# A change to a kernel

A Trainium2 kernel in Tile for eight cores. Each change is traced through the code before it is run; then its result is given, and at the end why.

## The inputs

From the reference program:

~~~python
D_MODEL = 2048
BATCH = 1
SEQ = 256
DEPTH = 1
CHUNK = 64
D_MIX = D_MODEL
D_LRU = D_MIX // 2
N_LRU_HEADS = 8
LRU_HEAD_DIM = D_LRU // N_LRU_HEADS
D_SC = D_MIX - D_LRU
N_SC_GROUPS = 16
SC_GROUP_DIM = D_SC // N_SC_GROUPS
LRU_CONV_W = 4
SC_CONV_W = 3
RG_C = 8.0
D_FF = 5632
EPS = 1e-6
D_IN = 2 * D_LRU + 3 * D_SC
kernel_name = "hybrid_rglru_shortconv_macaron_block"
_drawn_inputs = setup_float32
def setup_float32(seed: int = 0) -> dict:
    key = jax.random.key(0)
    ks = jax.random.split(key, 32)
    f32 = jnp.float32
    def nrm(k, shape, fan_in):
        return jax.random.normal(k, shape, f32) * (fan_in ** -0.5)
    def gain(k, shape):
        return 1.0 + 0.05 * jax.random.normal(k, shape, f32)
    L = DEPTH
    u = jax.random.uniform(ks[20], (L, D_LRU), f32, 0.9, 0.999)
    a0 = u ** (1.0 / RG_C)
    lam = jnp.log(a0) - jnp.log1p(-a0)
    return {
        "x": jax.random.normal(ks[0], (BATCH, SEQ, D_MODEL), f32),
        "ffn1_pre_g": gain(ks[1], (L, D_MODEL)),
        "ffn1_w_gate": nrm(ks[2], (L, D_MODEL, D_FF), D_MODEL),
        "ffn1_w_up": nrm(ks[3], (L, D_MODEL, D_FF), D_MODEL),
        "ffn1_w_down": nrm(ks[4], (L, D_FF, D_MODEL), D_FF),
        "ffn1_post_g": gain(ks[5], (L, D_MODEL)),
        "mix_pre_g": gain(ks[6], (L, D_MODEL)),
        "w_in": nrm(ks[7], (L, D_MODEL, D_IN), D_MODEL),
        "lru_conv_w": nrm(ks[8], (L, LRU_CONV_W, D_LRU), LRU_CONV_W),
        "lru_conv_b": 0.01 * jax.random.normal(ks[9], (L, D_LRU), f32),
        "lru_w_r": nrm(ks[10], (L, N_LRU_HEADS, LRU_HEAD_DIM, LRU_HEAD_DIM), LRU_HEAD_DIM),
        "lru_b_r": 0.01 * jax.random.normal(ks[11], (L, N_LRU_HEADS, LRU_HEAD_DIM), f32),
        "lru_w_i": nrm(ks[12], (L, N_LRU_HEADS, LRU_HEAD_DIM, LRU_HEAD_DIM), LRU_HEAD_DIM),
        "lru_b_i": 0.01 * jax.random.normal(ks[13], (L, N_LRU_HEADS, LRU_HEAD_DIM), f32),
        "lru_lambda": lam,
        "sc_conv_w": nrm(ks[14], (L, SC_CONV_W, D_SC), SC_CONV_W),
        "w_out": nrm(ks[15], (L, D_MIX, D_MODEL), D_MIX),
        "mix_post_g": gain(ks[16], (L, D_MODEL)),
        "ffn2_pre_g": gain(ks[17], (L, D_MODEL)),
        "ffn2_w_gate": nrm(ks[18], (L, D_MODEL, D_FF), D_MODEL),
        "ffn2_w_up": nrm(ks[19], (L, D_MODEL, D_FF), D_MODEL),
        "ffn2_w_down": nrm(ks[21], (L, D_FF, D_MODEL), D_FF),
        "ffn2_post_g": gain(ks[22], (L, D_MODEL)),
    }
def setup_float32(seed=0):
    import zlib
    import numpy as np
    out = dict(_drawn_inputs(seed))
    spreads = {}
    factors = {'lru_conv_b': 3.309, 'lru_b_r': 64.0, 'lru_b_i': 52.549, 'ffn2_post_g': 3.577}
    for name, (base, spread) in spreads.items():
        noise = np.random.default_rng([zlib.crc32(name.encode()), seed]).standard_normal(out[name].shape)
        drawn = base * np.exp(spread * noise) if base else spread * noise
        out[name] = __import__('jax').numpy.asarray(drawn.astype(out[name].dtype))
    for name, factor in factors.items():
        out[name] = (out[name] * factor).astype(out[name].dtype)
    return out
def setup_inputs():
    return {k: jnp.asarray(v).astype(jnp.bfloat16) for k, v in setup_float32(0).items()}
~~~

## The kernel

This version passes the check below.

~~~python
import concourse.tile as tile
import concourse.bass as bass
from concourse import mybir
from concourse.masks import make_identity
BF = mybir.dt.bfloat16
F32 = mybir.dt.float32
I32 = mybir.dt.int32
AX = ("core_a", "core_b", "hbm")
A = mybir.ActivationFunctionType
ALU = mybir.AluOpType
EPS = 1e-6
D = 2048
def input_shard_spec():
    spec = {}
    for f in ("ffn1", "ffn2"):
        spec[f + "_w_gate"] = (None, None, AX)
        spec[f + "_w_up"] = (None, None, AX)
        spec[f + "_w_down"] = (None, AX, None)
    spec["lru_conv_w"] = (None, None, AX)
    spec["lru_conv_b"] = (None, AX)
    spec["lru_w_r"] = (None, AX, None, None)
    spec["lru_w_i"] = (None, AX, None, None)
    spec["lru_b_r"] = (None, AX, None)
    spec["lru_b_i"] = (None, AX, None)
    spec["lru_lambda"] = (None, AX)
    spec["sc_conv_w"] = (None, None, AX)
    return spec
S = 0.41275518 ** 0.5
C1 = -1.32509287 / S
C0 = 1.91231805
MAGIC = 1597200000.0
def kernel(tc, ins, outs):
    nc = tc.nc
    pid = nc.partition_id()
    G = [list(range(8))]
    with (
        tc.sbuf_pool(name="w", bufs=1) as wp,
        tc.sbuf_pool(name="c", bufs=1) as cp,
        tc.sbuf_pool(name="s4", bufs=6) as sp4,
        tc.sbuf_pool(name="t", bufs=2) as tp,
        tc.sbuf_pool(name="big", bufs=1) as big,
        tc.psum_pool(name="ps", bufs=8) as pp,
    ):
        def bank(dtype=F32, n=512):
            return pp.tile([128, n], dtype, name="bank", tag="bank")
        def T(name, shape, dtype=F32):
            return tp.tile(shape, dtype, name=name)
        def rsqrt(x, out, name, n):
            y = T("rq_y" + name, [128, n])
            t = T("rq_t" + name, [128, n])
            nc.vector.tensor_scalar(y[:].bitcast(I32), x.bitcast(I32), -0.5, MAGIC, ALU.mult, ALU.add)
            nc.vector.scalar_tensor_tensor(t[:], y[:], S, y[:], ALU.mult, ALU.mult)
            nc.vector.tensor_tensor(t[:], t[:], x, ALU.mult)
            nc.vector.scalar_tensor_tensor(t[:], t[:], C1, t[:], ALU.add, ALU.mult)
            nc.vector.scalar_tensor_tensor(out, t[:], C0, y[:], ALU.add, ALU.mult)
        onesb = cp.tile([128, 128], BF, name="onesb")
        nc.vector.memset(onesb[:], 1.0)
        pre = cp.tile([128, 2], F32, name="pre")
        nc.scalar.activation(pre[:, 0:1], onesb[:, 0:1], A.Silu)
        warm = bank()
        for _ in range(20):
            nc.tensor.matmul(warm[:, 0:128], onesb[:], onesb[:], start=True, stop=True)
        xh = [sp4.tile([128, D], BF, name=f"xh{h}", tag="s4") for h in range(2)]
        xsrc = ins["x"][0]
        for h in range(2):
            for j in range(2):
                nc.sync.dma_start(out=xh[h][:, 1024 * j:1024 * j + 1024], in_=xsrc[128 * h:128 * h + 128, 1024 * j:1024 * j + 1024])
        grow = cp.tile([16, 128], BF, name="grow")
        nc.scalar.dma_start(out=grow[:], in_=ins["ffn1_pre_g"][0].rearrange("(a b) -> a b", b=128))
        idf = cp.tile([128, 128], F32, name="idf")
        make_identity(nc, idf[:])
        idb = cp.tile([128, 128], BF, name="idb")
        nc.vector.tensor_copy(idb[:], idf[:])
        prow_b = cp.tile([80, 128], BF, name="prow_b")
        nc.gpsimd.memset(prow_b[:], 0.0)
        q = nc.gpsimd
        for i, n in enumerate(("ffn1_post_g", "mix_pre_g", "mix_post_g", "ffn2_pre_g")):
            q.dma_start(out=prow_b[16 * i:16 * i + 16, :], in_=ins[n][0].rearrange("(a b) -> a b", b=128))
        q.dma_start(out=prow_b[64:68, :], in_=ins["lru_conv_w"][0])
        q.dma_start(out=prow_b[68:69, :], in_=ins["lru_conv_b"][:, :])
        q.dma_start(out=prow_b[69:70, :], in_=ins["lru_b_r"][0])
        q.dma_start(out=prow_b[70:71, :], in_=ins["lru_b_i"][0])
        q.dma_start(out=prow_b[71:72, :], in_=ins["lru_lambda"][:, :])
        q.dma_start(out=prow_b[72:75, :], in_=ins["sc_conv_w"][0])
        gprow = cp.tile([8, 256], BF, name="gprow")
        q.dma_start(out=gprow[:], in_=ins["ffn2_post_g"][0].rearrange("(c n) -> c n", n=256))
        flow = []
        def wdma(out, in_, depth):
            i = nc.sync.dma_start(out=out, in_=in_)
            if depth and len(flow) >= depth:
                tc.add_manual_dep(i.ins, flow[-depth].ins.name, mybir.DependencyInfo(mybir.DependencyClass.Sync, mybir.DependencyReason.DATA), reason="short DMA queue")
            flow.append(i)
        wgu = wp.tile([128, 16, 1408], BF, name="wgu")
        wdn = wp.tile([128, 6, D], BF, name="wdn")
        nc.gpsimd.memset(wdn[0:64, 0, :], 0.0)
        def load_gu(f, lo, hi, step, depth=None):
            g = ins[f + "_w_gate"][0].rearrange("(k p) n -> p k n", p=128)
            u = ins[f + "_w_up"][0].rearrange("(k p) n -> p k n", p=128)
            for k in range(lo, hi, step):
                wdma(wgu[:, k:k + step, 0:704], g[:, k:k + step, :], depth)
                wdma(wgu[:, k:k + step, 704:1408], u[:, k:k + step, :], depth)
        def load_dn(f, depth=None):
            s = ins[f + "_w_down"][0]
            wdma(wdn[64:128, 0, :], s[0:64, :], depth)
            m = s[64:704, :].rearrange("(k p) n -> p k n", p=128)
            for c in range(4):
                for a, b in ((0, 3), (3, 5)):
                    wdma(wdn[:, 1 + a:1 + b, 512 * c:512 * c + 512], m[:, a:b, 512 * c:512 * c + 512], depth)
        load_gu("ffn1", 0, 4, 1)
        xo = [sp4.tile([16, D], BF, name=f"xo{h}", tag="s4") for h in range(2)]
        for h in range(2):
            nc.sync.dma_start(out=xo[h][:], in_=xsrc[bass.ds(pid * 16 + 128 * h, 16), :])
        load_gu("ffn1", 4, 16, 1)
        load_dn("ffn1")
        win = cp.tile([128, 16, 5, 128], BF, name="win")
        wi = ins["w_in"][0].rearrange("(k p) (s n) -> p k s n", p=128, s=5)
        wri = cp.tile([128, 2, 128], BF, name="wri")
        nc.sync.dma_start(out=wri[:, 0, :], in_=ins["lru_w_r"][0, 0])
        nc.sync.dma_start(out=wri[:, 1, :], in_=ins["lru_w_i"][0, 0])
        for s in (0, 1, 3, 4, 2):
            for a, b in ((0, 6), (6, 11), (11, 16)):
                wdma(win[:, a:b, s, :], wi[:, a:b, s, bass.ds(pid * 128, 128)], 3)
        wout = cp.tile([128, 2, D], BF, name="wout")
        for c in range(2):
            for a in range(2):
                wdma(wout[:, a, 1024 * c:1024 * c + 1024], ins["w_out"][0][bass.ds(pid * 128 + 1024 * a, 128), 1024 * c:1024 * c + 1024], 3)
        sel = cp.tile([128, 16], BF, name="sel")
        with nc.allow_low_precision("0/1 matrix"):
            nc.vector.tensor_reduce(out=sel[:], in_=idf[:].rearrange("p (r t) -> p t r", r=8), axis=mybir.AxisListType.X, op=ALU.add)
        onesd = cp.tile([128, 128], BF, name="onesd")
        nc.gpsimd.memset(onesd[:], 1.0 / D)
        onesf = cp.tile([128, 128], F32, name="onesf")
        nc.gpsimd.memset(onesf[:], 1.0)
        epsm = cp.tile([128, 128], F32, name="epsm")
        nc.gpsimd.memset(epsm[:], EPS / 128)
        hids = [cp.tile([128, 6, 128], BF, name=f"hid{h}") for h in range(2)]
        for h in range(2):
            nc.gpsimd.memset(hids[h][0:64, 0, :], 0.0)
        rec = [cp.tile([128, D], BF, name=f"rec{h}") for h in range(2)]
        ev = [cp.tile([128, 8, 16, 16], BF, name=f"ev{h}") for h in range(2)]
        rbx = [cp.tile([128, 8, 16], F32, name=f"rbx{h}") for h in range(2)]
        recf = [t[:].rearrange("p (r n) -> p r n", r=8) for t in rec]
        evf = [t[:].rearrange("p r a t -> p r (a t)") for t in ev]
        shared = [t[:] for t in rec + ev + rbx]
        with tc.collective(replica_groups=G, shared_outs=shared, sems=36) as cc, tc.manual_schedule(engines={mybir.EngineType.PE, mybir.EngineType.Pool, mybir.EngineType.Activation}):
            sems = list(cc.sems)
            def bcast(dst, src, **kw):
                s = sems.pop(0)
                n = cc.remote_dma_broadcast_einops(dst, src, remote_sem=s, **kw)
                cc.wait_inc(s, n, acquire=[dst])
            def mm(out, l, r, st, sp_):
                nc.tensor.matmul(out, l, r, start=st, stop=sp_)
            g1pre = cp.tile([128, 16], F32, name="g1pre")
            uT0 = [cp.tile([128, 16, 128], BF, name=f"uT0{h}") for h in range(2)]
            hT = [cp.tile([128, 16, 16], F32, name=f"hT{h}") for h in range(2)]
            hg = [cp.tile([128, 16, 16], F32, name=f"hg{h}") for h in range(2)]
            pg_ = bank(BF, 1024)
            nc.tensor.transpose(pg_[:, 0:16], grow[:], idb[0:16, 0:16])
            nc.vector.tensor_copy(g1pre[:], pg_[:, 0:16])
            for h in range(2):
                db0 = 0
                for gi, n in enumerate((4, 3, 4, 2, 3)):
                    pt = bank(BF, 1024)
                    for i in range(n):
                        nc.tensor.transpose(pt[:, 128 * i:128 * i + 128], xh[h][:, 128 * (db0 + i):128 * (db0 + i) + 128], idb[:])
                    if gi % 2 == 0:
                        nc.vector.tensor_tensor(uT0[h][:, db0:db0 + n, :], pt[:, 0:128 * n].rearrange("p (a b) -> p a b", a=n), g1pre[:, db0:db0 + n].unsqueeze(2).to_broadcast([128, n, 128]), ALU.mult)
                    else:
                        for i in range(n):
                            nc.scalar.activation(uT0[h][:, db0 + i, :], pt[:, 128 * i:128 * i + 128], A.Copy, scale=g1pre[:, db0 + i:db0 + i + 1])
                    db0 += n
            rb0 = [cp.tile([128, 128], F32, name=f"rb0{h}") for h in range(2)]
            def x_rstd(h):
                junk = sp4.tile([128, D], BF, name="junk", tag="s4")
                ss = T("ss", [128, 2])
                rs = T("rs0", [128, 1])
                nc.scalar.activation(junk[:], xh[h][:], A.Square, accum_out=ss[:, 0:1])
                nc.vector.tensor_scalar(ss[:, 1:2], ss[:, 0:1], 1.0 / D, EPS, ALU.mult, ALU.add)
                rsqrt(ss[:, 1:2], rs[:], "1", 1)
                dg = T("dg", [128, 128])
                nc.vector.tensor_scalar(dg[:], idf[:], rs[:], None, ALU.mult)
                def f():
                    b = bank()
                    mm(b[:, 0:128], onesf[:], dg[:], True, True)
                    nc.vector.tensor_copy(rb0[h][:], b[:, 0:128])
                return f
            pT = cp.tile([128, 80], F32, name="pT")
            g1post, gmpre, gmpost, g2pre = [pT[:, 16 * i:16 * i + 16] for i in range(4)]
            sp = cp.tile([128, 8], F32, name="sp")
            c4, n4 = sp[:, 1:2], sp[:, 2:3]
            gpg = cp.tile([128, 2, 16], F32, name="gpg")
            dcw = cp.tile([128, 10, 128], BF, name="dcw")
            e16 = cp.tile([128, 16], F32, name="e16")
            bd = cp.tile([128, 128], F32, name="bd")
            rep = cp.tile([8, 16, 8], BF, name="rep")
            gpf = cp.tile([128, 256], F32, name="gpf")
            def params():
                pb = bank(BF, 1024)
                nc.tensor.transpose(pb[:, 0:80], prow_b[:], idb[0:80, 0:80])
                nc.vector.tensor_copy(pT[:], pb[:, 0:80])
                nc.vector.tensor_scalar(g1post, g1post, 0.5, None, ALU.mult)
                nc.vector.tensor_tensor(gpg[:, 0, :], g1post, gmpre, ALU.mult)
                nc.vector.tensor_tensor(gpg[:, 1, :], gmpost, g2pre, ALU.mult)
                nc.scalar.activation(sp[:, 0:1], pT[:, 71:72], A.Softplus, scale=-1.0)
                nc.scalar.activation(sp[:, 3:4], sp[:, 0:1], A.Silu)
                nc.vector.tensor_scalar(sp[:, 1:2], sp[:, 0:1], -4.0, None, ALU.mult)
                nc.vector.tensor_scalar(sp[:, 2:3], sp[:, 0:1], 4.0, None, ALU.mult)
                for j, col in enumerate((64, 65, 66, 67, 68, 69, 70, 72, 73, 74)):
                    nc.vector.tensor_scalar(dcw[:, j, :], idf[:], pT[:, col:col + 1], None, ALU.mult)
                nc.vector.tensor_reduce(out=e16[:], in_=idf[:].rearrange("p (t c) -> p t c", c=8), axis=mybir.AxisListType.X, op=ALU.add)
                nc.vector.tensor_scalar(bd[:].rearrange("p (t c) -> p t c", c=8), e16[:].unsqueeze(2).to_broadcast([128, 16, 8]), 1.0 / D, None, ALU.mult)
                nc.vector.tensor_copy(rep[:], idf[0:8, 0:8].unsqueeze(1).to_broadcast([8, 16, 8]))
                b = bank()
                mm(b[:, 0:256], rep[:].rearrange("k t c -> k (t c)"), gprow[:], True, True)
                nc.vector.tensor_scalar(gpf[:], b[:, 0:256], 0.5, None, ALU.mult)
            def res_x(h):
                px = bank()
                for db in range(16):
                    mm(px[:, 16 * db:16 * db + 16], xo[h][:, 128 * db:128 * db + 128], idb[0:16, 0:16], True, True)
                nc.vector.tensor_copy(hT[h][:], px[:, 0:256].rearrange("p (a b) -> p a b", a=16))
                nc.gpsimd.tensor_tensor(hg[h][:], hT[h][:], gmpre.unsqueeze(2).to_broadcast([128, 16, 16]), ALU.mult)
            class Mix:
                def __init__(self):
                    self.ev = []
                def add(self, t, fn):
                    self.ev.append((t, fn))
                    self.ev.sort(key=lambda e: e[0])
                def due(self):
                    while self.ev and self.ev[0][0] <= 0:
                        self.ev.pop(0)[1]()
                def run(self, fill):
                    for cost, fn in fill:
                        self.due()
                        fn()
                        self.ev = [(t - cost, f) for t, f in self.ev]
                def need(self, e, attr):
                    while not getattr(e, attr):
                        self.wait(max(0.0, self.ev[0][0]))
                def wait(self, dt):
                    self.ev = [(t - dt, f) for t, f in self.ev]
                    self.due()
                def flush(self):
                    while self.ev:
                        self.wait(self.ev[0][0])
            mix = Mix()
            def spin(n):
                b = bank()
                for _ in range(n):
                    mm(b[:, 0:128], onesb[:], onesb[:], True, True)
            class GU:
                def __init__(self, mov, rb, hid):
                    self.mov, self.rb, self.hid, self.b, self.k = mov, rb, hid, None, 0
                def one(self, i, k, first, last):
                    if self.b is None:
                        self.b = [bank() for _ in range(3)]
                    mm(self.b[i // 4][:, 128 * (i % 4):128 * (i % 4) + 128], wgu[:, k, 128 * i:128 * i + 128], self.mov(k), first, last)
                TAIL = 4
                def step(self):
                    k = self.k
                    if k < 16 - self.TAIL:
                        self.k += 1
                        mix.run([(0.066, lambda i=i: self.one(i, k, k == 0 and i % 4 == 0, False)) for i in range(11)])
                        return
                    self.k = 16
                    self.begin()
                    for i in range(11):
                        mix.run([(0.066, lambda k=k: self.one(i, k, False, k == 15 and i in (3, 7, 10))) for k in range(16 - self.TAIL, 16)])
                        if i in (3, 7, 10):
                            self.finish(i)
                def begin(self):
                    self.gm = big.tile([128, 6, 128], F32, name="gm")
                    self.sil = big.tile([128, 6, 128], F32, name="sil")
                def finish(self, i):
                    b = [x[:].rearrange("p (a n) -> p a n", a=4) for x in self.b]
                    gm, sil, hid = self.gm, self.sil, self.hid
                    rb = lambda n, lo=0: self.rb[lo:128].unsqueeze(1).to_broadcast([128 - lo, n, 128])
                    if i == 3:
                        nc.vector.tensor_tensor(gm[:, 0:4, :], b[0], rb(4), ALU.mult)
                        nc.scalar.activation(sil[64:128, 0:4, :], gm[0:64, 0:4, :], A.Silu)
                        nc.scalar.activation(sil[0:64, 1:5, :], gm[64:128, 0:4, :], A.Silu)
                    elif i == 7:
                        nc.vector.tensor_tensor(gm[:, 4:6, :], b[1][:, 0:2, :], rb(2), ALU.mult)
                        nc.vector.tensor_tensor(hid[64:128, 0, :], sil[64:128, 0, :], gm[64:128, 5, :], ALU.mult)
                        nc.scalar.activation(sil[64:128, 4:6, :], gm[0:64, 4:6, :], A.Silu)
                        nc.scalar.activation(sil[0:64, 5, :], gm[64:128, 4, :], A.Silu)
                        nc.vector.tensor_tensor(sil[:, 1:3, :], sil[:, 1:3, :], rb(2), ALU.mult)
                        nc.vector.tensor_tensor(hid[:, 1:3, :], sil[:, 1:3, :], b[1][:, 2:4, :], ALU.mult)
                        nc.vector.tensor_tensor(sil[:, 3:6, :], sil[:, 3:6, :], rb(3), ALU.mult)
                    else:
                        nc.vector.tensor_tensor(hid[:, 3:6, :], sil[:, 3:6, :], b[2][:, 0:3, :], ALU.mult)
            def down_block(c, lhs, w, part, after, split=False, act=(0, 1, 2, 3)):
                b = [None]
                n = len(lhs)
                def cols(v):
                    if split:
                        return v.rearrange("p (c n) -> p c n", n=256)[:, 4 * (c % 2):4 * (c % 2) + 4, 128 * (c // 2):128 * (c // 2) + 128]
                    return v[:, 512 * c:512 * c + 512]
                def ps(v):
                    return v.rearrange("p (c n) -> p c n", n=128) if split else v
                def f(i):
                    if i == 0:
                        b[0] = bank()
                    mm(ps(b[0][:]), lhs[i][0](), cols(w[:, lhs[i][1], :]), i == 0, i == n - 1)
                    if i == n - 1:
                        if c not in act:
                            nc.vector.tensor_copy(cols(part[:]), ps(b[0][:]))
                        else:
                            nc.scalar.copy(cols(part[:]), ps(b[0][:]))
                        after(c)
                mix.run([(0.263, lambda i=i: f(i)) for i in range(n)])
            def ffn_lhs(gu):
                return [((lambda k=k: gu.hid[:, k, :]), k) for k in range(6)]
            class Exchange:
                def __init__(self, s, gpost, gpre, gpg, offs):
                    self.offs = offs
                    self.s, self.h, self.gpost, self.gpre, self.gpg = s, s % 2, gpost, gpre, gpg
                    self.part = sp4.tile([128, D], BF, name="part", tag="s4")
                    self.red_b = None
                    self.sent_u = self.sent_r = False
                def piece(self, c):
                    h = self.h
                    bcast(rec[h][:, 512 * c:512 * c + 512], self.part[:, 512 * c:512 * c + 512], rearrange="R (S t) c -> S (R t) c")
                    if self.offs:
                        mix.add(self.offs[c // 3], lambda: self.red(c))
                def red(self, c):
                    h = self.h
                    if c == 0:
                        self.red_b = bank()
                    for i in range(4):
                        db = 4 * c + i
                        mm(self.red_b[:, 16 * db:16 * db + 16], rec[h][:, 128 * db:128 * db + 128], sel[:], True, True)
                    if c == 3:
                      with tc.high_priority():
                        r = self.red_b[:, 0:256]
                        r3 = r.rearrange("p (a t) -> p a t", a=16)
                        self.sq = T("sq", [128, 16, 16], BF)
                        nc.scalar.activation(self.sq[:].rearrange("p a t -> p (a t)"), r, A.Square)
                        self.rgg = T("rgg", [128, 16, 16])
                        nc.vector.tensor_tensor(self.rgg[:], r3, self.gpg.unsqueeze(2).to_broadcast([128, 16, 16]), ALU.mult)
                        self.rg = T("rg", [128, 16, 16])
                        nc.vector.tensor_tensor(self.rg[:], r3, self.gpost.unsqueeze(2).to_broadcast([128, 16, 16]), ALU.mult)
                        if self.offs:
                            mix.add(self.offs[2], self.stat1)
                def rstd(self, sq, out):
                    b = bank()
                    mm(b[:, 0:16], epsm[:], onesf[:, 0:16], True, False)
                    for a in range(16):
                        mm(b[:, 0:16], onesd[:], sq[:, a, :], False, a == 15)
                    rsqrt(b[:, 0:16], out, "16", 16)
                def stat1(self):
                    with tc.high_priority():
                        self.stat1_()
                    self.sent_u = True
                    if self.offs:
                        mix.add(self.offs[3], self.stat2)
                def stat1_(self):
                    h = self.h
                    rs = T("rs", [128, 16])
                    self.rstd(self.sq, rs[:])
                    us = T("us", [128, 16, 16], BF)
                    t = T("ut", [128, 16, 16])
                    for j in range(2):
                        sl = slice(8 * j, 8 * j + 8)
                        nc.vector.tensor_tensor(t[:, sl, :], self.rgg[:, sl, :], rs[:].unsqueeze(1).to_broadcast([128, 8, 16]), ALU.mult)
                        nc.vector.tensor_tensor(us[:, sl, :], t[:, sl, :], hg[h][:, sl, :], ALU.add)
                        bcast(ev[h][:, :, sl, :].rearrange("p r a t -> p r (a t)"), us[:, sl, :].rearrange("p a t -> p (a t)"), repeat="R p f -> S p R f")
                    t1 = T("t1", [128, 16, 16])
                    nc.vector.tensor_tensor(t1[:], self.rg[:], rs[:].unsqueeze(1).to_broadcast([128, 16, 16]), ALU.mult)
                    nc.vector.tensor_tensor(hT[h][:], t1[:], hT[h][:], ALU.add)
                    self.sq2 = T("sq2", [128, 16, 16], BF)
                    nc.scalar.activation(self.sq2[:], hT[h][:], A.Square)
                def stat2(self):
                    rs = T("rs2", [128, 16])
                    with tc.high_priority():
                        self.rstd(self.sq2, rs[:])
                        bcast(rbx[self.h][:], rs[:], repeat="R p f -> S p R f")
                    self.sent_r = True
                    if self.s < 2:
                        nc.vector.tensor_tensor(hg[self.h][:], hT[self.h][:], g2pre.unsqueeze(2).to_broadcast([128, 16, 16]), ALU.mult)
                    if self.s >= 2:
                        hrow_prep(self.h)
            hrow = [cp.tile([128, 2, 128], F32, name=f"hrow{h}") for h in range(2)]
            def hrow_prep(h):
                h2c = big.tile([128, 2, 16, 8], F32, name="h2c")
                for i in range(2):
                    nc.gpsimd.tensor_copy(h2c[:, i, :, :], hT[h][:].rearrange("p (c i) t -> p i t c", i=2)[:, i, :, :])
                def tr():
                    b = bank()
                    for i in range(2):
                        nc.tensor.transpose(b[:, 128 * i:128 * i + 128], h2c[:, i].rearrange("p t c -> p (t c)"), idf[:])
                    nc.vector.tensor_copy(hrow[h][:], b[:, 0:256].rearrange("p (j n) -> p j n", j=2))
                mix.add(6.0, tr)
            gu = [GU(lambda k, h=h: uT0[h][:, k, :], rb0[h][:], hids[h]) for h in range(2)]
            xr = [x_rstd(h) for h in range(2)]
            ex = [Exchange(0, g1post, gmpre, gpg[:, 0, :], (4.0, 3.5, 0.8, 3.2))]
            side = {3: params, 5: xr[0], 6: xr[1], 8: lambda: res_x(0), 9: lambda: res_x(1)}
            gu[0].step()
            for k in range(1, 13):
                gu[0].step()
                if 2 <= k < 12:
                    gu[1].step()
                if k in side:
                    side[k]()
            gu[1].step()
            gu[1].step()
            for c in range(3):
                down_block(c, ffn_lhs(gu[0]), wdn, ex[0].part, ex[0].piece)
            gu[1].step()
            down_block(3, ffn_lhs(gu[0]), wdn, ex[0].part, ex[0].piece)
            ex.append(Exchange(1, g1post, gmpre, gpg[:, 0, :], None))
            for c in range(4):
                down_block(c, ffn_lhs(gu[1]), wdn, ex[1].part, ex[1].piece)
                if c == 1:
                    nc.scalar.activation(sp[:, 4:5], ex[1].part[:, 0:1], A.Exp)
            load_gu("ffn2", 0, 16, 2, 2)
            xbuf = cp.tile([128, 4 + 256], BF, name="xbuf")
            vbuf = cp.tile([128, 2 + 256], BF, name="vbuf")
            hs = cp.tile([128, 256], F32, name="hs")
            nc.gpsimd.memset(xbuf[:, 0:3], 0.0)
            nc.gpsimd.memset(vbuf[:, 0:2], 0.0)
            class Mixer:
                def __init__(self, h):
                    self.h, self.o = h, 128 * h
                    self.y = T("y", [128, 2, 128], BF)
                    self.rb = rbx[h][:].rearrange("p r t -> p (r t)")
                def zin(self, s, out):
                    mix.run([(0.066, lambda k=k: mm(out, win[:, k, s, :], ev[self.h][:, :, k, :], k == 0, k == 15)) for k in range(16)])
                def x(self):
                    o = self.o
                    self.zx = bank()
                    mix.need(ex[self.h], "sent_u")
                    self.zin(0, self.zx[:, 0:128])
                    mix.need(ex[self.h], "sent_r")
                    nc.vector.tensor_tensor(xbuf[:, 3 + o:3 + o + 128], self.zx[:, 0:128], self.rb, ALU.mult)
                def gate(self):
                    self.zg = bank()
                    self.zin(1, self.zg[:, 0:128])
                    gz = T("gz", [128, 128])
                    q = T("gq", [128, 128])
                    nc.vector.tensor_tensor(gz[:], self.zg[:, 0:128], self.rb, ALU.mult)
                    nc.scalar.activation(q[:], gz[:], A.Square)
                    nc.vector.scalar_tensor_tensor(q[:], q[:], 1.0 / 0.044715, gz[:], ALU.add, ALU.mult)
                    nc.scalar.activation(q[:], q[:], A.Tanh, scale=0.7978845608028654 * 0.044715)
                    nc.vector.scalar_tensor_tensor(q[:], q[:], 1.0, gz[:], ALU.add, ALU.mult)
                    self.gelu = q
                def conv(self):
                    o = self.o
                    pc = self.zx[:, 128:256]
                    mm(pc, dcw[:, 4, :], onesb[:], True, False)
                    for k in range(4):
                        mm(pc, dcw[:, k, :], xbuf[:, o + k:o + k + 128], False, k == 3)
                    self.xc = T("xc", [128, 128], BF)
                    nc.vector.tensor_copy(self.xc[:], pc)
                def gates(self):
                    h, o = self.h, self.o
                    pg = bank()
                    for j in range(2):
                        mm(pg[:, 128 * j:128 * j + 128], dcw[:, 5 + j, :], onesb[:], j == 0, False)
                    for j in range(2):
                        mm(pg[:, 128 * j:128 * j + 128], wri[:, j, :], self.xc[:], False, j == 1)
                    tri = T("tri", [128, 2, 128])
                    nc.scalar.activation(tri[:].rearrange("p a b -> p (a b)"), pg[:, 0:256], A.Tanh, scale=0.5)
                    a = T("a", [128, 128])
                    a2 = T("a2", [128, 128])
                    th = T("th", [128, 128])
                    nc.scalar.activation(a[:], tri[:, 0, :], A.Exp, scale=c4, bias=c4)
                    nc.scalar.activation(th[:], tri[:, 0, :], A.Tanh, scale=n4, bias=n4)
                    nc.scalar.activation(a2[:], a[:], A.Square)
                    m2 = T("m2", [128, 128])
                    nc.vector.scalar_tensor_tensor(m2[:], a2[:], 1.0, th[:], ALU.add, ALU.mult)
                    bx = T("bx", [128, 128])
                    nc.vector.scalar_tensor_tensor(bx[:], tri[:, 1, :], 1.0, self.xc[:], ALU.add, ALU.mult)
                    rm = T("rm", [128, 128])
                    rsqrt(m2[:], rm[:], "128", 128)
                    nc.vector.tensor_tensor(bx[:], bx[:], m2[:], ALU.mult)
                    nc.vector.tensor_tensor(bx[:], bx[:], rm[:], ALU.mult)
                    init = 0.0 if h == 0 else hs[:, 127:128]
                    nc.vector.tensor_tensor_scan(hs[:, o:o + 128], a[:], bx[:], init, ALU.mult, ALU.add)
                    nc.vector.scalar_tensor_tensor(self.y[:, 0, :], self.gelu[:], 0.25, hs[:, o:o + 128], ALU.mult, ALU.mult)
                def c(self):
                    self.zc = bank()
                    self.zin(3, self.zc[:, 0:128])
                    rb2 = T("rb2", [128, 128])
                    nc.scalar.activation(rb2[:], self.rb, A.Square)
                    self.cs = T("cs", [128, 128])
                    nc.vector.tensor_tensor(self.cs[:], self.zc[:, 0:128], rb2[:], ALU.mult)
                def xx(self):
                    o = self.o
                    self.zin(4, self.zg[:, 128:256])
                    nc.vector.tensor_tensor(vbuf[:, 2 + o:2 + o + 128], self.zg[:, 128:256], self.cs[:], ALU.mult)
                def b(self):
                    self.zin(2, self.zc[:, 128:256])
                    self.bs = T("bs", [128, 128])
                    nc.vector.tensor_tensor(self.bs[:], self.zc[:, 128:256], self.rb, ALU.mult)
                def sc(self):
                    o = self.o
                    pv = self.zx[:, 256:384]
                    for k in range(3):
                        mm(pv, dcw[:, 7 + k, :], vbuf[:, o + k:o + k + 128], k == 0, k == 2)
                    nc.vector.tensor_tensor(self.y[:, 1, :], pv, self.bs[:], ALU.mult)
                def out(self, e):
                    lhs = [((lambda: self.y[:, 1, :]), 1), ((lambda: self.y[:, 0, :]), 0)]
                    for c in range(4):
                        down_block(c, lhs, wout, e.part, e.piece)
            m = [Mixer(0), Mixer(1)]
            mix.need(ex[0], "sent_r")
            m[0].x()
            ex[1].red(0)
            m[0].gate()
            ex[1].red(1)
            m[0].conv()
            ex[1].red(2)
            m[0].c()
            ex[1].red(3)
            m[0].gates()
            m[0].xx()
            ex[1].stat1()
            m[0].b()
            m[0].sc()
            spin(16)
            ex[1].stat2()
            m[1].x()
            m[1].gate()
            ex.append(Exchange(2, gmpost, g2pre, gpg[:, 1, :], None))
            m[0].out(ex[2])
            m[1].conv()
            m[1].c()
            m[1].gates()
            ex[2].red(0)
            ex[2].red(1)
            m[1].xx()
            ex[2].red(2)
            ex[2].red(3)
            m[1].b()
            ex[2].stat1()
            m[1].sc()
            spin(16)
            ex[2].stat2()
            ex.append(Exchange(3, gmpost, g2pre, gpg[:, 1, :], (4.0, 3.5, 0.8, 3.2)))
            m[1].out(ex[3])
            nc.scalar.activation(sp[:, 5:6], m[1].y[:, 0, 0:1], A.Silu)
            mix.need(ex[2], "sent_u")
            gu2 = [GU(lambda k, h=h: ev[h][:, :, k, :], rbx[h][:].rearrange("p r t -> p (r t)"), hids[h]) for h in range(2)]
            for k in range(12):
                gu2[0].step()
                if k == 6:
                    load_dn("ffn2", 3)
                if k >= 8:
                    mix.need(ex[3], "sent_u")
                    gu2[1].step()
            mix.need(ex[2], "sent_r")
            gu2[0].step()
            mix.need(ex[3], "sent_r")
            while gu2[1].k < 16:
                gu2[1].step()
            def final(h, part_):
                st = {}
                def red(j):
                    if j == 0:
                        st["b"] = bank()
                    b = st["b"]
                    for r in range(8):
                        mm(b[:, 128 * j:128 * j + 128], idb[:], recf[h][:, r, 128 * j:128 * j + 128], r == 0, r == 7)
                    if j == 1:
                        junk = T("junkf", [128, 256], BF)
                        ss = T("ssf", [128, 1])
                        nc.scalar.activation(junk[:], b[:, 0:256], A.Square, accum_out=ss[:])
                        fg = T("fg", [128, 256])
                        nc.vector.tensor_tensor(fg[:], b[:, 0:256], gpf[:], ALU.mult)
                        st["ss"], st["fg"] = ss, fg
                        mix.add(0.4, stat)
                def stat():
                    b = bank()
                    mm(b[:, 0:1], epsm[:], onesf[:, 0:1], True, False)
                    mm(b[:, 0:1], bd[:], st["ss"][:], False, True)
                    ms = T("msf", [128, 2])
                    rsqrt(b[:, 0:1], ms[:, 1:2], "f", 1)
                    ob = T("ob", [128, 256], BF)
                    nc.vector.scalar_tensor_tensor(ob[:], st["fg"][:], ms[:, 1:2], hrow[h][:].rearrange("p j n -> p (j n)"), ALU.mult, ALU.add)
                    bcast(evf[h], ob[:], repeat="R p f -> S p R f")
                    dst = outs[0][0][128 * h:128 * h + 128, :].rearrange("(r t) (c n) -> (t c) r n", r=8, n=256)
                    nc.sync.dma_start(out=dst, in_=evf[h])
                def send(c):
                    if c % 2 == 1:
                        j = c // 2
                        bcast(recf[h][:, :, 128 * j:128 * j + 128], part_[:].rearrange("p (c n) -> p c n", n=256)[:, :, 128 * j:128 * j + 128], rearrange="R (S t) c n -> S (t c) R n")
                        mix.add(4.0 if j == 0 else 3.0, lambda: red(j))
                return send
            for h in range(2):
                part_ = sp4.tile([128, D], BF, name="part", tag="s4")
                snd = final(h, part_)
                for c in range(4):
                    down_block(c, ffn_lhs(gu2[h]), wdn, part_, snd, True, act=(1, 3))
            mix.flush()
~~~

## The check

Each version is built for the chip and then run in the instruction-level simulator with its race detector on. The run must end, and the outputs must be finite and agree with the reference within bounds. A version can fail by a data race, a semaphore race, a deadlock, NaN or inf, wrong values, a read of memory that it has not written, or a refusal by the build. The simulator fills memory that was never written with NaN and refuses most reads of bytes that still belong to an earlier tile. Tile gives a tile its slot at its first write; tiles of one tag take their slots in the order in which the code first writes them, while other ready work may be reordered; a deadlock over slots is found when the kernel is built. The race detector takes semaphore waits and drains, with what follows from them, as order. Queue order serves between TensorE's matmuls and transposes, except in the row-tile case below; on another engine it does not order a compute instruction's write after an earlier compute instruction's read, whatever the distance. It also counts as data races, when nothing orders them, two engines on one PSUM bank and 32-partition quadrant, reads included; two matmuls from different row tiles of one tiling mode into one bank and quadrant; and two Pool instructions in which different Q7 cores both read or both write the same 16 partitions, the cores being counted from each operand's start partition. A wait on an engine's compute instruction covers its earlier compute instructions. Most reads of SBUF or PSUM bytes last written under another tensor's name are refused, padding included.

## Change 1, to the kernel above

~~~diff
--- before.py
+++ after.py
@@ -142,7 +142,7 @@
         recf = [t[:].rearrange("p (r n) -> p r n", r=8) for t in rec]
         evf = [t[:].rearrange("p r a t -> p r (a t)") for t in ev]
         shared = [t[:] for t in rec + ev + rbx]
-        with tc.collective(replica_groups=G, shared_outs=shared, sems=36) as cc, tc.manual_schedule(engines={mybir.EngineType.PE, mybir.EngineType.Pool, mybir.EngineType.Activation}):
+        with tc.collective(replica_groups=G, shared_outs=shared, sems=36) as cc, tc.manual_schedule(engines={mybir.EngineType.PE, mybir.EngineType.Pool, mybir.EngineType.Activation, mybir.EngineType.DVE}):
             sems = list(cc.sems)
             def bcast(dst, src, **kw):
                 s = sems.pop(0)
@@ -153,7 +153,6 @@
             g1pre = cp.tile([128, 16], F32, name="g1pre")
             uT0 = [cp.tile([128, 16, 128], BF, name=f"uT0{h}") for h in range(2)]
             hT = [cp.tile([128, 16, 16], F32, name=f"hT{h}") for h in range(2)]
-            hg = [cp.tile([128, 16, 16], F32, name=f"hg{h}") for h in range(2)]
             pg_ = bank(BF, 1024)
             nc.tensor.transpose(pg_[:, 0:16], grow[:], idb[0:16, 0:16])
             nc.vector.tensor_copy(g1pre[:], pg_[:, 0:16])
@@ -188,7 +187,6 @@
             g1post, gmpre, gmpost, g2pre = [pT[:, 16 * i:16 * i + 16] for i in range(4)]
             sp = cp.tile([128, 8], F32, name="sp")
             c4, n4 = sp[:, 1:2], sp[:, 2:3]
-            gpg = cp.tile([128, 2, 16], F32, name="gpg")
             dcw = cp.tile([128, 10, 128], BF, name="dcw")
             e16 = cp.tile([128, 16], F32, name="e16")
             bd = cp.tile([128, 128], F32, name="bd")
@@ -199,8 +197,6 @@
                 nc.tensor.transpose(pb[:, 0:80], prow_b[:], idb[0:80, 0:80])
                 nc.vector.tensor_copy(pT[:], pb[:, 0:80])
                 nc.vector.tensor_scalar(g1post, g1post, 0.5, None, ALU.mult)
-                nc.vector.tensor_tensor(gpg[:, 0, :], g1post, gmpre, ALU.mult)
-                nc.vector.tensor_tensor(gpg[:, 1, :], gmpost, g2pre, ALU.mult)
                 nc.scalar.activation(sp[:, 0:1], pT[:, 71:72], A.Softplus, scale=-1.0)
                 nc.scalar.activation(sp[:, 3:4], sp[:, 0:1], A.Silu)
                 nc.vector.tensor_scalar(sp[:, 1:2], sp[:, 0:1], -4.0, None, ALU.mult)
@@ -218,7 +214,6 @@
                 for db in range(16):
                     mm(px[:, 16 * db:16 * db + 16], xo[h][:, 128 * db:128 * db + 128], idb[0:16, 0:16], True, True)
                 nc.vector.tensor_copy(hT[h][:], px[:, 0:256].rearrange("p (a b) -> p a b", a=16))
-                nc.gpsimd.tensor_tensor(hg[h][:], hT[h][:], gmpre.unsqueeze(2).to_broadcast([128, 16, 16]), ALU.mult)
             class Mix:
                 def __init__(self):
                     self.ev = []
@@ -280,10 +275,10 @@
                         nc.scalar.activation(sil[0:64, 1:5, :], gm[64:128, 0:4, :], A.Silu)
                     elif i == 7:
                         nc.vector.tensor_tensor(gm[:, 4:6, :], b[1][:, 0:2, :], rb(2), ALU.mult)
+                        nc.vector.tensor_tensor(sil[:, 1:3, :], sil[:, 1:3, :], rb(2), ALU.mult)
                         nc.vector.tensor_tensor(hid[64:128, 0, :], sil[64:128, 0, :], gm[64:128, 5, :], ALU.mult)
                         nc.scalar.activation(sil[64:128, 4:6, :], gm[0:64, 4:6, :], A.Silu)
                         nc.scalar.activation(sil[0:64, 5, :], gm[64:128, 4, :], A.Silu)
-                        nc.vector.tensor_tensor(sil[:, 1:3, :], sil[:, 1:3, :], rb(2), ALU.mult)
                         nc.vector.tensor_tensor(hid[:, 1:3, :], sil[:, 1:3, :], b[1][:, 2:4, :], ALU.mult)
                         nc.vector.tensor_tensor(sil[:, 3:6, :], sil[:, 3:6, :], rb(3), ALU.mult)
                     else:
@@ -311,36 +306,37 @@
             def ffn_lhs(gu):
                 return [((lambda k=k: gu.hid[:, k, :]), k) for k in range(6)]
             class Exchange:
-                def __init__(self, s, gpost, gpre, gpg, offs):
-                    self.offs = offs
-                    self.s, self.h, self.gpost, self.gpre, self.gpg = s, s % 2, gpost, gpre, gpg
+                def __init__(self, s, gpost, gpre, offs=None):
+                    self.s, self.h, self.gpost, self.gpre, self.offs = s, s % 2, gpost, gpre, offs
                     self.part = sp4.tile([128, D], BF, name="part", tag="s4")
-                    self.red_b = None
+                    self.red_b, self.nred = None, 0
                     self.sent_u = self.sent_r = False
+                def later(self, i, fn):
+                    if self.offs:
+                        mix.add(self.offs[i], fn)
                 def piece(self, c):
                     h = self.h
                     bcast(rec[h][:, 512 * c:512 * c + 512], self.part[:, 512 * c:512 * c + 512], rearrange="R (S t) c -> S (R t) c")
-                    if self.offs:
-                        mix.add(self.offs[c // 3], lambda: self.red(c))
+                    self.later(c // 3, lambda: self.red(c))
                 def red(self, c):
                     h = self.h
+                    if c < self.nred:
+                        return
+                    while self.nred < c:
+                        self.red(self.nred)
+                    self.nred = c + 1
                     if c == 0:
                         self.red_b = bank()
                     for i in range(4):
                         db = 4 * c + i
                         mm(self.red_b[:, 16 * db:16 * db + 16], rec[h][:, 128 * db:128 * db + 128], sel[:], True, True)
                     if c == 3:
-                      with tc.high_priority():
                         r = self.red_b[:, 0:256]
-                        r3 = r.rearrange("p (a t) -> p a t", a=16)
                         self.sq = T("sq", [128, 16, 16], BF)
                         nc.scalar.activation(self.sq[:].rearrange("p a t -> p (a t)"), r, A.Square)
-                        self.rgg = T("rgg", [128, 16, 16])
-                        nc.vector.tensor_tensor(self.rgg[:], r3, self.gpg.unsqueeze(2).to_broadcast([128, 16, 16]), ALU.mult)
                         self.rg = T("rg", [128, 16, 16])
-                        nc.vector.tensor_tensor(self.rg[:], r3, self.gpost.unsqueeze(2).to_broadcast([128, 16, 16]), ALU.mult)
-                        if self.offs:
-                            mix.add(self.offs[2], self.stat1)
+                        nc.vector.tensor_tensor(self.rg[:], r.rearrange("p (a t) -> p a t", a=16), self.gpost.unsqueeze(2).to_broadcast([128, 16, 16]), ALU.mult)
+                        self.later(2, self.stat1)
                 def rstd(self, sq, out):
                     b = bank()
                     mm(b[:, 0:16], epsm[:], onesf[:, 0:16], True, False)
@@ -348,35 +344,28 @@
                         mm(b[:, 0:16], onesd[:], sq[:, a, :], False, a == 15)
                     rsqrt(b[:, 0:16], out, "16", 16)
                 def stat1(self):
-                    with tc.high_priority():
-                        self.stat1_()
-                    self.sent_u = True
-                    if self.offs:
-                        mix.add(self.offs[3], self.stat2)
-                def stat1_(self):
                     h = self.h
                     rs = T("rs", [128, 16])
                     self.rstd(self.sq, rs[:])
-                    us = T("us", [128, 16, 16], BF)
-                    t = T("ut", [128, 16, 16])
-                    for j in range(2):
-                        sl = slice(8 * j, 8 * j + 8)
-                        nc.vector.tensor_tensor(t[:, sl, :], self.rgg[:, sl, :], rs[:].unsqueeze(1).to_broadcast([128, 8, 16]), ALU.mult)
-                        nc.vector.tensor_tensor(us[:, sl, :], t[:, sl, :], hg[h][:, sl, :], ALU.add)
-                        bcast(ev[h][:, :, sl, :].rearrange("p r a t -> p r (a t)"), us[:, sl, :].rearrange("p a t -> p (a t)"), repeat="R p f -> S p R f")
                     t1 = T("t1", [128, 16, 16])
                     nc.vector.tensor_tensor(t1[:], self.rg[:], rs[:].unsqueeze(1).to_broadcast([128, 16, 16]), ALU.mult)
                     nc.vector.tensor_tensor(hT[h][:], t1[:], hT[h][:], ALU.add)
+                    us = T("us", [128, 16, 16], BF)
+                    for j in range(2):
+                        sl = slice(8 * j, 8 * j + 8)
+                        nc.vector.tensor_tensor(us[:, sl, :], hT[h][:, sl, :], self.gpre[:, sl].unsqueeze(2).to_broadcast([128, 8, 16]), ALU.mult)
+                        bcast(ev[h][:, :, sl, :].rearrange("p r a t -> p r (a t)"), us[:, sl, :].rearrange("p a t -> p (a t)"), repeat="R p f -> S p R f")
+                    self.sent_u = True
+                    self.later(3, self.hsq)
+                def hsq(self):
                     self.sq2 = T("sq2", [128, 16, 16], BF)
-                    nc.scalar.activation(self.sq2[:], hT[h][:], A.Square)
+                    nc.scalar.activation(self.sq2[:], hT[self.h][:], A.Square)
+                    self.later(4, self.stat2)
                 def stat2(self):
                     rs = T("rs2", [128, 16])
-                    with tc.high_priority():
-                        self.rstd(self.sq2, rs[:])
-                        bcast(rbx[self.h][:], rs[:], repeat="R p f -> S p R f")
+                    self.rstd(self.sq2, rs[:])
+                    bcast(rbx[self.h][:], rs[:], repeat="R p f -> S p R f")
                     self.sent_r = True
-                    if self.s < 2:
-                        nc.vector.tensor_tensor(hg[self.h][:], hT[self.h][:], g2pre.unsqueeze(2).to_broadcast([128, 16, 16]), ALU.mult)
                     if self.s >= 2:
                         hrow_prep(self.h)
             hrow = [cp.tile([128, 2, 128], F32, name=f"hrow{h}") for h in range(2)]
@@ -392,7 +381,7 @@
                 mix.add(6.0, tr)
             gu = [GU(lambda k, h=h: uT0[h][:, k, :], rb0[h][:], hids[h]) for h in range(2)]
             xr = [x_rstd(h) for h in range(2)]
-            ex = [Exchange(0, g1post, gmpre, gpg[:, 0, :], (4.0, 3.5, 0.8, 3.2))]
+            ex = [Exchange(0, g1post, gmpre, (3.5, 2.4, 0.8, 2.0, 0.6))]
             side = {3: params, 5: xr[0], 6: xr[1], 8: lambda: res_x(0), 9: lambda: res_x(1)}
             gu[0].step()
             for k in range(1, 13):
@@ -406,12 +395,11 @@
             for c in range(3):
                 down_block(c, ffn_lhs(gu[0]), wdn, ex[0].part, ex[0].piece)
             gu[1].step()
+            nc.scalar.activation(sp[:, 4:5], gu[1].sil[:, 5, 0:1], A.Exp)
             down_block(3, ffn_lhs(gu[0]), wdn, ex[0].part, ex[0].piece)
-            ex.append(Exchange(1, g1post, gmpre, gpg[:, 0, :], None))
+            ex.append(Exchange(1, g1post, gmpre))
             for c in range(4):
                 down_block(c, ffn_lhs(gu[1]), wdn, ex[1].part, ex[1].piece)
-                if c == 1:
-                    nc.scalar.activation(sp[:, 4:5], ex[1].part[:, 0:1], A.Exp)
             load_gu("ffn2", 0, 16, 2, 2)
             xbuf = cp.tile([128, 4 + 256], BF, name="xbuf")
             vbuf = cp.tile([128, 2 + 256], BF, name="vbuf")
@@ -439,10 +427,14 @@
                     q = T("gq", [128, 128])
                     nc.vector.tensor_tensor(gz[:], self.zg[:, 0:128], self.rb, ALU.mult)
                     nc.scalar.activation(q[:], gz[:], A.Square)
+                    self.gelu, self.gz = q, gz
+                def gelu1(self):
+                    q, gz = self.gelu, self.gz
                     nc.vector.scalar_tensor_tensor(q[:], q[:], 1.0 / 0.044715, gz[:], ALU.add, ALU.mult)
                     nc.scalar.activation(q[:], q[:], A.Tanh, scale=0.7978845608028654 * 0.044715)
+                def gelu2(self):
+                    q, gz = self.gelu, self.gz
                     nc.vector.scalar_tensor_tensor(q[:], q[:], 1.0, gz[:], ALU.add, ALU.mult)
-                    self.gelu = q
                 def conv(self):
                     o = self.o
                     pc = self.zx[:, 128:256]
@@ -466,13 +458,18 @@
                     nc.scalar.activation(a[:], tri[:, 0, :], A.Exp, scale=c4, bias=c4)
                     nc.scalar.activation(th[:], tri[:, 0, :], A.Tanh, scale=n4, bias=n4)
                     nc.scalar.activation(a2[:], a[:], A.Square)
-                    m2 = T("m2", [128, 128])
-                    nc.vector.scalar_tensor_tensor(m2[:], a2[:], 1.0, th[:], ALU.add, ALU.mult)
-                    bx = T("bx", [128, 128])
-                    nc.vector.scalar_tensor_tensor(bx[:], tri[:, 1, :], 1.0, self.xc[:], ALU.add, ALU.mult)
+                    self.tri, self.a, self.a2, self.th = tri, a, a2, th
+                def lru1(self):
+                    self.bx, self.m2 = T("bx", [128, 128]), T("m2", [128, 128])
+                    bx, m2 = self.bx, self.m2
+                    nc.vector.scalar_tensor_tensor(bx[:], self.tri[:, 1, :], 1.0, self.xc[:], ALU.add, ALU.mult)
+                    nc.vector.scalar_tensor_tensor(m2[:], self.a2[:], 1.0, self.th[:], ALU.add, ALU.mult)
+                    nc.vector.tensor_tensor(bx[:], bx[:], m2[:], ALU.mult)
+                def lru2(self):
+                    h, o = self.h, self.o
+                    bx, a = self.bx, self.a
                     rm = T("rm", [128, 128])
-                    rsqrt(m2[:], rm[:], "128", 128)
-                    nc.vector.tensor_tensor(bx[:], bx[:], m2[:], ALU.mult)
+                    rsqrt(self.m2[:], rm[:], "128", 128)
                     nc.vector.tensor_tensor(bx[:], bx[:], rm[:], ALU.mult)
                     init = 0.0 if h == 0 else hs[:, 127:128]
                     nc.vector.tensor_tensor_scan(hs[:, o:o + 128], a[:], bx[:], init, ALU.mult, ALU.add)
@@ -506,26 +503,35 @@
             mix.need(ex[0], "sent_r")
             m[0].x()
             ex[1].red(0)
+            ex[1].red(1)
             m[0].gate()
-            ex[1].red(1)
             m[0].conv()
+            m[0].gelu1()
             ex[1].red(2)
             m[0].c()
+            m[0].gates()
+            m[0].gelu2()
+            m[0].lru1()
             ex[1].red(3)
-            m[0].gates()
             m[0].xx()
             ex[1].stat1()
+            m[0].lru2()
+            ex[1].hsq()
             m[0].b()
             m[0].sc()
-            spin(16)
+            spin(24)
             ex[1].stat2()
             m[1].x()
+            ex.append(Exchange(2, gmpost, g2pre))
+            m[0].out(ex[2])
             m[1].gate()
-            ex.append(Exchange(2, gmpost, g2pre, gpg[:, 1, :], None))
-            m[0].out(ex[2])
             m[1].conv()
+            m[1].gelu1()
             m[1].c()
             m[1].gates()
+            nc.scalar.activation(sp[:, 5:6], m[1].a2[:, 0:1], A.Silu)
+            m[1].gelu2()
+            m[1].lru1()
             ex[2].red(0)
             ex[2].red(1)
             m[1].xx()
@@ -533,12 +539,13 @@
             ex[2].red(3)
             m[1].b()
             ex[2].stat1()
+            m[1].lru2()
+            ex[2].hsq()
             m[1].sc()
             spin(16)
+            ex.append(Exchange(3, gmpost, g2pre, (3.5, 2.4, 0.8, 2.0, 0.6)))
+            m[1].out(ex[3])
             ex[2].stat2()
-            ex.append(Exchange(3, gmpost, g2pre, gpg[:, 1, :], (4.0, 3.5, 0.8, 3.2)))
-            m[1].out(ex[3])
-            nc.scalar.activation(sp[:, 5:6], m[1].y[:, 0, 0:1], A.Silu)
             mix.need(ex[2], "sent_u")
             gu2 = [GU(lambda k, h=h: ev[h][:, :, k, :], rbx[h][:].rearrange("p r t -> p (r t)"), hids[h]) for h in range(2)]
             for k in range(12):
~~~

### Trace

1. The hunks, in order.
   - `manual_schedule` gains `EngineType.DVE`, so VectorE follows code order.
   - `hg`, `gpg`, their two products in `params` and the Pool product in `res_x` go.
   - `finish(7)`: `sil[:, 1:3]` times `rb(2)` moves up two VectorE lines.
   - `Exchange`: a new signature, `later`, `nred`, five offsets. `rgg`, `ut` and `high_priority` go. `us` now comes from `hT`, and `hsq` is split off.
   - The Exp warm-up now reads `gu[1].sil[:, 5, 0:1]`.
   - `gate` splits into `gelu1`/`gelu2`, and `gates` into `lru1`/`lru2`.
   - The mixer calls are reordered; `spin(24)`; the Silu warm-up reads `m[1].a2`; `ex[2].stat2` follows `m[1].out(ex[3])`.

2. Is a removed name still used? `hg` was used in `res_x`, `stat1_` and `stat2`; all three uses are deleted. `gpg` was used in `params`, `red` and four constructors; all four now pass `(s, gpost, gpre[, offs])`. `stat1_` has no caller left. No dangling name remains, and SBUF use falls.

3. Does VectorE in code order create a cycle? Slots apart, a cycle needs a VectorE line that waits for something issued later in code. `x_rstd` emits Square, `rsqrt` and `dg`; its returned `f` later writes `rb0`, at `side` 5 and 6, before `finish` at k=12 reads it. The `uT0` products follow their own transposes. In `lru2`, `tri`, `a`, `a2`, `th` and `xc` come from earlier lines. Every VectorE input has its producer earlier in code, so only slots remain.

4. Do banks run out? There are 8 slots of tag "bank". At k=3 `gu[0]` and `gu[1]` hold 6; `params` takes `pb` (7), released by the copy to `pT`, then `b` (8). At `m[0]`: `zx`, `ex[1].red_b`, `zg`, `zc`, `pg` make 5, and a spin or `rstd` bank makes 6. At `m[1]`: `zx`, an output bank, `zg`, `zc`, `pg`, `ex[2].red_b`; output banks are freed by ScalarE copies that stand earlier in code. In the second FFN the two GUs hold 6. `ex[3].red_b` is released by `self.rg` before `stat1` sets `sent_u`, which `gu2[1]` needs. Then one `rstd` or `tr` bank at a time. Never above 8, and each release lies earlier in code than the claim needing it.

5. `finish(7)`: are the moved operands ready? `sil[64:128, 0:4]` and `sil[0:64, 1:5]` are written in `finish(3)`, so slots 1 and 2 are whole. The next line uses `sil[64:128, 0]` and `gm[64:128, 5]`, outside 1:3. `hid[:, 1:3]` still follows the product. The values are unchanged.

6. Does the Exp warm-up read bytes never written? `gu[1]` takes 10 steps for k=2..11, then 2, so its counter is 12 and the step after block 2 runs the tail. `begin` makes `sil`, and `finish(7)` writes `sil[64:128, 4:6]` and `sil[0:64, 5]`: slot 5 is whole, then scaled. The tile is `gu[1]`'s; the next "sil" comes only with `gu2`. The value is a gated activation of moderate size, and column 4 of `sp` has no reader. The Silu warm-up reads `a2[:, 0:1]`, written by `gates` directly before.

7. Is `us` the same quantity? Before: r·gpost·gpre·rs + h·gpre. Now `hT` = r·gpost·rs + h, then `us` = hT·`gpre[:, sl]`. `ex[0]`, `ex[1]` get `gmpre`; `ex[2]`, `ex[3]` get `g2pre`. `g1post` has already been halved in `params` at k=3, before any `red`. The sums agree up to rounding. The halves j=0, 1 cover 0:8 and 8:16, and every operand is in SBUF.

8. Do the offsets call things in the wrong order? For `ex[3]`, blocks are 2·0.263 = 0.526 apart. With piece 0 at 0, `red(0)` is due at 3.5, `red(1)` at 4.03, `red(2)` at 4.55, `red(3)` at 1.58+2.4 = 3.98. So `red(3)` comes before `red(1)`. Its `while self.nred < c` runs 1 and 2 first, with `nred` going 1, 2, 3, then 4. The later `red(1)` and `red(2)` return at `c < self.nred`. The `red_b` bank is created at c=0 only. `later(2)`, `later(3)`, `later(4)` chain `stat1`, `hsq`, `stat2` once each, so there is no second broadcast. For `ex[0]` the GU tail (44·0.066 = 2.9) separates pieces 2 and 3, so the order is natural.

9. Where `offs` is None, is each stage called by hand? `ex[1]`: red 0, 1, 2, 3, `stat1`, `hsq`, `stat2`. `ex[2]`: the same, with `stat2` after `m[1].out`. `sq2` exists before each `stat2`. `mix.need` never waits on an empty list: `ex[1]`'s two flags are set before `m[1].x`, `ex[2]`'s before `gu2`, and `ex[3]` has events pending.

10. Semaphores: each exchange takes 4+2+1 = 7, four give 28, and `final` takes 2·(2+1) = 6. That is 34 of 36, each used once. Every core runs the same order.

11. Can a remote write land on bytes still being read? `rec[1]` is rewritten by `ex[3]`. A sender has passed `m[1].x`, which needs `rbx[1]` from every core, sent after `sq2`, `hT`, `rg` and `red`. `ev[0]` and `rbx[0]` are rewritten by `ex[2].stat1`/`stat2`. Those need all `ex[2]` parts, and a part needs `y[:, 0]` (through `gelu` and `hs`) and `y[:, 1]` (through `bs`, `vbuf`, `cs`). All five `zin` and all `rb` reads of `m[0]`, `rb2` included, lie behind these. `ex[2].stat2` moving later only lengthens this. The chain holds for half 1 through `m[1].out`, and for `final` through `hid`.

12. The mixer split: `bx` = (tri1+1)·xc·m2, then ·rm; the same factors. `m[0].lru2` precedes `m[0].out`, and `m[1].lru2` precedes `m[1].out`; `hs[:, 127:128]` is written by `m[0].lru2`. `gelu1`, `gelu2` precede `lru2` in both halves. Pool T has two slots per name, and `tri`, `a2`, `th`, `m2`, `bx`, `gq`, `gz` have two users each.

13. Accumulation flags: the PSUM page of the Trainium skill says a matmul that opens a group clears the bits of its whole bank in the quadrants written. `conv` opens in `zx` after `x` finished there; `xx` opens in `zg` and `b` in `zc` after their first groups closed; `red_b` matmuls are single. No open group shares a bank with a new opening.

14. Same-bank access by two engines: `red_b` is read by ScalarE (`sq`) and VectorE (`rg`), both through one tile that Tile tracks by bank. Removing `high_priority` takes away no wait.

15. Weighing: no fault was followed to a failure. The riskiest new access is the out-of-order `red(3)` of `ex[3]`, closed by `while self.nred < c: self.red(self.nred)`; next is the remote rewrite of `rbx[0]`, closed by step 11. How the builder treats VectorE in fixed order beside the collective is not printed, which leaves some doubt. The forecast is that it passes.

Verdict before the run: it passes the check (chance of passing: 83 in 100).

### Result

The version passed the check.

## Why change 1 passed

A near version read memory that it had not written, or went out of bounds:

~~~text
concourse.bass_interp.WorkerFailure: Worker process crashed during simulation: 1 (exit code 1), 2 (exit code 1), 5 (exit code 1), 6 (exit code 1), 8 (exit code 1)
Worker 1 raised RuntimeError: Attempt to read data for psum tensor bank_1591 (id: 63) accessed memory that's potentially conflicting with
- bank_1507 (line 45, id: 55)
~~~

From that version to this one:

~~~diff
--- before.py
+++ after.py
@@ -310,5 +310,5 @@
                     self.s, self.h, self.gpost, self.gpre, self.offs = s, s % 2, gpost, gpre, offs
                     self.part = sp4.tile([128, D], BF, name="part", tag="s4")
-                    self.red_b = None
+                    self.red_b, self.nred = None, 0
                     self.sent_u = self.sent_r = False
                 def later(self, i, fn):
@@ -321,4 +321,9 @@
                 def red(self, c):
                     h = self.h
+                    if c < self.nred:
+                        return
+                    while self.nred < c:
+                        self.red(self.nred)
+                    self.nred = c + 1
                     if c == 0:
                         self.red_b = bank()
~~~

The place that could most easily have broken is `red` in `ex[3]`. Its offsets are now `(3.5, 2.4, 0.8, 2.0, 0.6)`, and each block of `m[1].out(ex[3])` costs 2 × 0.263 = 0.526. With piece 0 at 0, `red(0)` falls due at 3.5, `red(3)` at 1.578 + 2.4 = 3.978, `red(1)` at 4.026 and `red(2)` at 4.552. So `red(3)` comes up second. It reads all of `self.red_b[:, 0:256]`, while pieces 1 and 2 fill columns 64 to 191.

`while self.nred < c: self.red(self.nred)` issues the missing pieces first, and `if c < self.nred: return` drops the later calls.

The near version differs only by these lines. Its message refuses a read of `bank_1591` that meets bytes of `bank_1507`: `ex[3].red_b` columns 64 to 191, still an earlier tile's. The message does not name the exchange, but `ex[1]` and `ex[2]` call `red` by hand in order and `ex[0]` keeps its order, so only in `ex[3]` do the added lines change anything. The deciding rule is the checker's: most reads of bytes last written under another tensor's name are refused.

Before the change, offsets 4.0 and 3.5 kept the order: `red(2)` at 1.052 + 4.0 = 5.052, `red(3)` at 1.578 + 3.5 = 5.078, 0.026 apart. In `ex[0]` the GU tail (44 × 0.066 = 2.904) separates pieces 2 and 3.

The trace in hindsight. The forecast was right. Step 8 decided it: it computed 3.5, 3.98, 4.03 and 4.55, saw `red(3)` overtake `red(1)`, and closed it with the `nred` loop, the very lines the near version lacks.

Step 1 is false in "moves up two VectorE lines": the product passes one VectorE line, `hid[64:128, 0, :]`, and two ScalarE activations. Step 5's conclusion does not depend on it. Step 3 is loose where it names `tri`, `a2`, `th` and `xc` under `lru2`: `lru1` reads these, and `lru2` reads `m2`, `bx` and `a`. All of them are still produced earlier in code, so its conclusion holds.

The open doubt in step 15, VectorE in fixed order beside the collective, is settled for build and simulator by the pass; a chip was not run.

To carry over. When the delays of queued pieces change, compute each piece's due time from block cost plus offset, and check that the piece which reads the whole PSUM tile cannot be called before those that fill it, or that a line forces them first.
